# A change to a kernel

A Trainium2 kernel in Tile. Each change is traced through the code before it is run; then its result is given, and at the end why.

## The inputs

From the reference program:

~~~python
D_MODEL = 1024
BATCH = 1
SEQ = 1024
DEPTH = 1
DEC_BATCH = 8
DEC_SEQ = 1
PAST_LEN = 4096
PAGE_SIZE = 128
H_A = 4
DH_A = 64
DV_A = 2 * DH_A
D_A = H_A * DV_A
H_B = 8
P_B = 64
D_B = H_B * P_B
G_B = 2
N_B = 128
CONV_B = D_B + 2 * G_B * N_B
H_C = 4
DK_C = 128
DV_C = 128
D_C = H_C * DV_C
CONV_C = 2 * H_C * DK_C + D_C
CONV_W = 4
D_MIX = D_A + D_B + D_C
IN_SPLITS = (2 * H_A * DH_A, 2 * H_A * DH_A, D_A, CONV_B, H_B, CONV_C, H_C, H_C, D_MIX)
N_IN = sum(IN_SPLITS)
REL_BUCKETS = 32
REL_MAX_DIST = 128
Q_BLOCK = 128
CHUNK = 64
EPS = 1e-6
POOL_NUM = 5
POOL_DEN = 4
kernel_name = 'hybrid_diffattn_ssd_gdn_decoder_step'
~~~

The reference program's inputs, by name, type and shape:

~~~text
x_prompt: float32 [1, 1024, 1024]
x_sample: float32 [8, 1, 1024]
c_prompt: float32 [1, 1024]
c_sample: float32 [8, 1024]
cache_k: float32 [1, 320, 128, 4, 128]
cache_v: float32 [1, 320, 128, 4, 128]
state_ssm: float32 [1, 8, 8, 64, 128]
state_ssm_conv: float32 [1, 8, 3, 1024]
state_gdn: float32 [1, 8, 4, 128, 128]
state_gdn_conv: float32 [1, 8, 3, 1536]
page_table: int32 [8, 32]
w_ada: float32 [1, 1024, 3072]
b_ada: float32 [1, 3072]
w_in: float32 [1, 1024, 5648]
w_out: float32 [1, 1536, 1024]
rel_bias: float32 [32, 4]
attn_lambda: float32 [1, 4, 64]
attn_subln_g: float32 [1, 128]
ssm_conv_w: float32 [1, 4, 1024]
ssm_conv_b: float32 [1, 1024]
ssm_dt_bias: float32 [1, 8]
ssm_A_log: float32 [1, 8]
ssm_D: float32 [1, 8]
ssm_norm_g: float32 [1, 512]
gdn_conv_w: float32 [1, 4, 1536]
gdn_dt_bias: float32 [1, 4]
gdn_A_log: float32 [1, 4]
gdn_norm_g: float32 [1, 128]
final_norm_g: float32 [1024]
~~~

## The kernel

This version passes the check below. Parts that the changes do not touch are left out, as marked.

~~~python
import math
from contextlib import ExitStack, contextmanager
import concourse.bass as bass
import concourse.tile as tile
from concourse import bass_isa, mybir
from concourse.masks import make_identity
from concourse._compat import with_exitstack
F32 = mybir.dt.float32
F32R = mybir.dt.float32r
BF16 = mybir.dt.bfloat16
I32 = mybir.dt.int32
AF = mybir.ActivationFunctionType
# ... lines 13 to 16 left out
P = 128
D = 1024
T = 1024
NT = T // P
NS = 8
NTOK = T + NS
CH = 344
NPG = 32
NPOOL = 320
VB = 3
NA = 6
NH3 = 10
NAP = 14
KG0 = 2
KG1 = 2
KB = 3
SF = [0.05, 0.70]
OB = 100
OS = 0
# ... lines 36 to 43 stand in the diff
NU3 = 2
EX = 1
PQ = 4
NU = 12
NH = 11
EPS = 1e-6
NEG = -1.0e30
LAM_INIT = 0.8 - 0.6 * math.exp(0.0)
CQ, CK, CV, CX, CDT, CG, CB, CA, CZ = 0, 512, 1024, 1536, 2560, 2568, 4104, 4108, 4112
def rel_buckets():
    import numpy as np
    n = np.arange(256)
    large = 16 + (np.log(np.maximum(n, 1).astype(np.float32) / np.float32(16))
                  / np.float32(math.log(8.0)) * np.float32(16)).astype(np.int32)
    return [int(v) for v in np.where(n < 16, n, np.minimum(large, 31))]
def bl(ap, n):
    return ap.unsqueeze(len(ap.shape)).broadcast_to(list(ap.shape) + [n])
def bm(ap, n):
    return ap.unsqueeze(1).broadcast_to([ap.shape[0], n] + list(ap.shape[1:]))
@with_exitstack
def trunk_kernel(
    ctx, tc,
    x_prompt, x_sample, c_prompt, c_sample, cache_k, cache_v, state_ssm, state_ssm_conv,
    state_gdn, state_gdn_conv, page_table, w_ada, b_ada, w_in, w_out, rel_bias, attn_lambda,
# ... lines 68 to 71 left out
):
    nc = tc.nc
    V, S, G, TE, SP = nc.vector, nc.scalar, nc.gpsimd, nc.tensor, nc.sync
    const = ctx.enter_context(tc.tile_pool(name="const", bufs=1))
# ... lines 76 to 81 left out
    def psum_pools(**sizes):
        banks.close()
        PS.clear()
        for n, b in sizes.items():
            PS[n] = banks.enter_context(tc.tile_pool(name=n, bufs=b, space=PSUM))
    psum_pools(pj=2, pm=5)
    dr = ctx.enter_context(tc.tile_pool(name="dr", bufs=1, space=DRAM))
    top = ExitStack()
    kvs = [top.enter_context(tc.tile_pool(name="kvp", bufs=2))]
    hx = top.enter_context(tc.tile_pool(name="hx", bufs=16))
    wp = top.enter_context(tc.tile_pool(name="wp", bufs=4))
    LD, ST = SP, SP
# ... lines 94 to 101 left out
    def nm(s):
        uid[0] += 1
        return f"{s}_{uid[0]}"
    def unit(shape, dt=F32, n="u"):
        return up.tile(shape, dt, tag="u", name=nm(n))
    def half(shape=(P, 512), dt=F32, n="h"):
        return hp.tile(list(shape), dt, tag="h", name=nm(n))
    RING = {}
    rings = ["pm"]
    def bank(ring=None):
        r = ring or rings[-1]
        return PS[r].tile([P, 512], F32, tag="b", name=nm("b"))
    def small(shape, n, dt=F32, bufs=2):
        return sp.tile(shape, dt, tag=n, name=nm(n), bufs=bufs)
    def act(out, in_, func, bias=0.0, scale=1.0, accum=None):
        if accum is None:
            return S.activation(out, in_, func, bias=bias, scale=scale)
        return S.activation(out, in_, func, bias=bias, scale=scale, accum_out=accum)
    def tt(out, a, b, op):
        return V.tensor_tensor(out=out, in0=a, in1=b, op=op)
    def stt(out, a, s, b, op0, op1):
        return V.scalar_tensor_tensor(out=out, in0=a, scalar=s, in1=b, op0=op0, op1=op1)
    def rsqrt(out, ms, n):
# ... lines 125 to 127 left out
        act(out, t, AF.Exp, scale=-0.5)
        tt(t, out, out, ALU.mult)
        tt(t, t, ms, ALU.mult)
        V.tensor_scalar(out=t, in0=t, scalar1=-0.5, scalar2=1.5, op0=ALU.mult, op1=ALU.add)
        tt(out, out, t, ALU.mult)
    ident = const.tile([P, P], F32, name="ident")
# ... lines 134 to 137 left out
    G.memset(ones, 1.0)
    triu = const.tile([P, P], F32, name="triu")
    G.memset(triu, 1.0)
    G.affine_select(out=triu, in_=triu, pattern=[[1, P]], compare_op=ALU.is_ge, fill=0.0,
                    base=0, channel_multiplier=-1)
    mk = half([P, 2, 2, P], n="mk")
    G.memset(mk, 0.0)
    for c in range(2):
        for kd in range(2):
            G.affine_select(out=mk[:, c, kd], in_=mk[:, c, kd], pattern=[[1, P]], compare_op=ALU.is_ge,
# ... lines 148 to 152 left out
    NV = 110
    vrow = half([P, P], n="vrow")
    SP.dma_start(out=vrow[0:16], in_=b_ada[0, 0:2048].rearrange("(r p) -> r p", p=P))
    SP.dma_start(out=vrow[16:48], in_=ssm_conv_w[0].rearrange("i (t p) -> (i t) p", p=P))
    SP.dma_start(out=vrow[48:56], in_=ssm_conv_b[0].rearrange("(t p) -> t p", p=P))
    SP.dma_start(out=vrow[56:104], in_=gdn_conv_w[0].rearrange("i (t p) -> (i t) p", p=P))
    SP.dma_start(out=vrow[104:105], in_=attn_subln_g)
    SP.dma_start(out=vrow[105:109], in_=ssm_norm_g[0].rearrange("(t p) -> t p", p=P))
    SP.dma_start(out=vrow[109:110], in_=gdn_norm_g)
    pst = bank()
    TE.transpose(pst[:, 0:NV], vrow[0:NV, :], ident[0:NV, 0:NV])
    vec = const.tile([P, NV], F32, name="vec")
    V.tensor_copy(vec, pst[:, 0:NV])
    V.tensor_scalar_mul(vec[:, 104:105], vec[:, 104:105], 1.0 - LAM_INIT)
    mixd = dr.tile([NTOK, 3 * 512], F32, name="mixd")
    qfd = dr.tile([4, P, T], F32, name="qfd")
    kfd = dr.tile([4, P, T], F32, name="kfd")
    vd = dr.tile([T, 512], F32, name="vd")
    ycd = dr.tile([12, P, T], F32, name="ycd")
    yxd = dr.tile([8, P, T], F32, name="yxd")
    zfd = dr.tile([12, P, T], F32, name="zfd")
    gd = dr.tile([9, D], F32, name="gd")
# ... lines 175 to 178 left out
    def drive(*streams):
        st = [[g, float(total), 0.0] for g, total in streams]
        while st:
            s = min(st, key=lambda e: e[2] / e[1])
            try:
                rings.append(RING.get(s[0], rings[-1]))
                with boost(OFF.get(s[0], 0)):
                    s[2] += next(s[0])
            except StopIteration:
                st.remove(s)
            rings.pop()
    def take(g, amount):
        done = 0.0
        for c in g:
            done += c
            yield c
            if done >= amount:
                return
    def chain(*gs):
        for g in gs:
            yield from g
    def exp_ln_tables():
        tc.keep_in_program_order(S.preload_act_table_set("natural_log_exp_and_others"))
    c9 = unit([P, D], n="c9")
    SP.dma_start(out=c9[0:1, :], in_=c_prompt)
    SP.dma_start(out=c9[1:9, :], in_=c_sample)
    act(c9[0:9, :], c9[0:9, :], AF.Silu)
    exp_ln_tables()
    pst = bank()
    for k in range(8):
        TE.transpose(pst[:, k * 9:(k + 1) * 9], c9[0:9, k * P:(k + 1) * P], ident[0:9, 0:9])
    cT = const.tile([P, 8, 32], F32, name="cT")
# ... lines 211 to 239 stand in the diff
        r = P if t < NT else NS
        src = x_prompt[0, t * P:(t + 1) * P, :] if t < NT else x_sample.rearrange("b l d -> (b l) d")
        SP.dma_start(out=xt[0:r], in_=src)
        act(junk[0:r], xt[0:r], AF.Square, accum=ss[0:r, t:t + 1])
        xs_t.append(xt)
    def x_norm(a, b):
        V.tensor_scalar(out=ss[:, a:b], in0=ss[:, a:b], scalar1=1.0 / D, scalar2=EPS, op0=ALU.mult, op1=ALU.add)
        rsqrt(rst[:, a:b], ss[:, a:b], b - a)
# ... lines 248 to 281 stand in the diff
            w32 = wp.tile([P, 4, P], F32, tag="w32", name=nm("w32"), bufs=2)
# ... lines 283 to 305 stand in the diff
                    for a, b in ((hi, hh), (hi, hl), (lo, hh)):
                        TE.matmul(ps[:, 0:N], a, b[k][:, sl], start=(i == 0), stop=(i == 23))
# ... lines 308 to 314 stand in the diff
    a16 = const.tile([P, 16], F32, name="a16")
    spl = const.tile([P, 9, 16], F32, name="spl")
    lnb = const.tile([P, 9, 4], F32, name="lnb")
    beta = const.tile([P, 9, 4], F32, name="beta")
    dA = const.tile([P, 9, 16], F32, name="dA")
    gc = const.tile([P, 8, 16], F32, name="gc")
    gt = const.tile([P, 8, 16], F32, name="gt")
    egt = const.tile([P, 8, 16], F32, name="egt")
    egc = const.tile([P, 8, 16], F32, name="egc")
    dec = const.tile([P, 8, 16], F32, name="dec")
    tail = const.tile([P, 20, 11], F32, name="tail")
    w16 = const.tile([P, 8, 16], F32, name="w16")
    SP.dma_start(out=w16[:, :, 0:8], in_=w_in[0, :, CDT:CDT + 8].rearrange("(k p) c -> p k c", p=P))
    SP.dma_start(out=w16[:, :, 8:16], in_=w_in[0, :, CB:CB + 8].rearrange("(k p) c -> p k c", p=P))
    w16r = half([P, 8, 64], F32R, n="w16r")
    G.memset(w16r.bitcast(F32), 0.0)
    act(w16r[:, :, 0:16], w16, AF.Copy)
    tt(w16r[:, :, 32:48], w16, w16r[:, :, 0:16].bitcast(F32), ALU.subtract)
    b16 = const.tile([P, 16], F32, name="b16")
    G.memset(b16, 0.0)
    G.memset(a16, 0.0)
    SP.dma_start(out=b16[:, 0:8], in_=ssm_dt_bias.broadcast_to([P, 8]))
    SP.dma_start(out=b16[:, 12:16], in_=gdn_dt_bias.broadcast_to([P, 4]))
    SP.dma_start(out=a16[:, 0:8], in_=ssm_A_log.broadcast_to([P, 8]))
    SP.dma_start(out=a16[:, 12:16], in_=gdn_A_log.broadcast_to([P, 4]))
# ... lines 340 to 343 left out
    def small_cols():
        s16 = unit([64, NTOK], n="s16")
        for n in range(3):
            ps = bank("pj")
            sl = slice(n * CH, (n + 1) * CH)
            for k in range(8):
                TE.matmul(ps[0:64, 0:CH], w16r[:, k, :], hh[k][:, sl], start=(k == 0), stop=False)
                TE.matmul(ps[0:64, 0:CH], w16r[:, k, :], hl[k][:, sl], start=False, stop=(k == 7))
            S.copy(s16[:, sl], ps[0:64, 0:CH])
        pst = bank()
        for t in range(NT):
            TE.matmul(pst[:, t * 16:(t + 1) * 16], s16[:, t * P:(t + 1) * P], sel16, start=True, stop=True)
        TE.matmul(pst[0:NS, 128:144], s16[:, T:NTOK], sel16, start=True, stop=True, skip_group_check=True)
        X = half([P, 9, 16], n="X")
        G.memset(X[:, 8, :], 0.0)
# ... lines 359 to 362 left out
        act(Lp, Lp, AF.Exp, scale=-1.0)
        act(Lp, Lp, AF.Ln, bias=1.0)
        stt(spl, X, 0.0, Lp, ALU.max, ALU.add)
        stt(lnb, X[:, :, 8:12], 0.0, Lp[:, :, 8:12], ALU.min, ALU.subtract)
        act(beta, lnb, AF.Exp)
        tt(dA, spl, bm(a16, 9), ALU.mult)
        pst = bank()
# ... lines 370 to 375 left out
        tt(dec, gt, gc, ALU.subtract)
# ... lines 377 to 379 left out
        V.tensor_scalar(out=m, in0=m, scalar1=1.0 / w, scalar2=EPS, op0=ALU.mult, op1=ALU.add)
# ... lines 381 to 383 left out
    def finish_head(o, m, col):
        r = rms_scale(m, 8, P, P)
        tt(o, o, bl(r, P), ALU.mult)
        ST.dma_start(out=mixd[0:T, col:col + P].rearrange("(t p) c -> p t c", p=P), in_=o)
    def finish_sample(o, col):
# ... lines 389 to 392 left out
        V.tensor_reduce(out=m, in_=sq, axis=AX.X, op=ALU.add)
        r = rms_scale(m, 4, NS, P)
        tt(o3, o3, bl(r, P), ALU.mult)
        ST.dma_start(out=mixd[T:NTOK, col:col + 512], in_=o)
    al = half([P, 4, 64], n="al")
    SP.dma_start(out=al, in_=attn_lambda.broadcast_to([P, 4, 64]))
# ... lines 399 to 402 left out
    V.tensor_reduce(out=l2, in_=ltmp, axis=AX.X, op=ALU.add)
    act(l2, l2, AF.Exp)
    nlam = const.tile([P, 1], F32, name="nlam")
    tt(nlam, l2[:, 1:2], l2[:, 0:1], ALU.subtract)
    V.tensor_scalar_add(nlam, nlam, -LAM_INIT)
    rb = small([4, 32], "rb", bufs=1)
    with nc.allow_non_contiguous_dma(reason="128 elements of a bias table"):
        SP.dma_start(out=rb, in_=rel_bias.rearrange("b h -> h b"))
    V.tensor_scalar(out=rb, in0=rb, scalar1=rb[:, 31:32], scalar2=None, op0=ALU.subtract)
    rf = half([4, 384], n="rf")
    G.memset(rf, NEG)
# ... lines 414 to 420 left out
    SP.dma_start(out=relw, in_=rf.unsqueeze(1).broadcast_to([4, P, 384]))
    pst = bank()
# ... lines 423 to 428 left out
    def q_item(h):
        qt = [None]
        def sink(n, ps):
            if n == 0:
                qt[0] = unit([P, NTOK], n="qT")
            S.mul(qt[0][:, n * CH:(n + 1) * CH], ps, 0.125)
            if n == 2:
                V.tensor_copy(qkS[:, 0, h, :], qt[0][:, T:NTOK])
                S.dma_start(out=qfd[h], in_=qt[0][:, 0:T])
        return (CQ + h * P, sink, 0)
    def k_item(h):
        kt = [None]
        def sink(n, ps):
            if n == 0:
                kt[0] = unit([P, NTOK], n="kT")
            k = kt[0]
            S.copy(k[:, n * CH:(n + 1) * CH], ps)
            if n < 2:
                return
            V.tensor_copy(qkS[:, 1, h, :], k[:, T:NTOK])
            S.dma_start(out=kfd[h], in_=k[:, 0:T])
            for hf in range(2):
                pst = bank()
                for i in range(4):
                    t = 4 * hf + i
# ... lines 454 to 456 left out
                ST.dma_start(out=k_prompt[0, 0, hf * 512:(hf + 1) * 512, h, :].rearrange("(t p) d -> p t d", p=P), in_=ko)
        return (CK + h * P, sink, 0)
    def v_item(h):
        vt = [None]
        def sink(n, ps):
            if n == 0:
                vt[0] = unit([P, NTOK], n="vT")
            v = vt[0]
            S.copy(v[:, n * CH:(n + 1) * CH], ps)
            if n < 2:
                return
            V.tensor_copy(vSf[:, h, :], v[:, T:NTOK])
            for hf in range(2):
                pst = bank()
                for i in range(4):
                    t = 4 * hf + i
# ... lines 473 to 475 left out
                rows = slice(hf * 512, (hf + 1) * 512)
# ... lines 477 to 479 left out
    def sample_v():
        pst = bank()
        for h in range(4):
            TE.transpose(pst[0:NS, h * P:(h + 1) * P], vSf[:, h, :], ident)
        S.copy(vS, pst[0:NS, :])
# ... lines 485 to 487 left out
    def ahalf(shape, n):
        return ap_[0].tile(list(shape), F32, tag="a", name=nm(n))
    qms = []
    def q_load(h, j):
        t = qms[(h * (T // QC) + j) % len(qms)]
        for m in range(2):
            r_ = slice(64 * m, 64 * m + 64)
            LD.dma_start(out=t[r_, m], in_=qfd[h, r_, j * QC:(j + 1) * QC])
        return t
    def attn_load(h):
        kT = unit([P, T], n="kTh")
        LD.dma_start(out=kT, in_=kfd[h])
        vh = unit([P, 8, P], n="vh")
# ... lines 501 to 503 left out
    def attention_begin():
        bt = unit([P, 4, 256], n="bt")
# ... lines 506 to 508 left out
        bts.append(bt)
        for _ in range(3):
            t = half([P, 2, QC], n="qm")
            for m in range(2):
                G.memset(t[64 - 64 * m:128 - 64 * m, m], 0.0)
            qms.append(t)
# ... lines 515 to 523 left out
    def attn_head(h, q, kT, vh):
        o = unit([P, 8, P], n="oA")
        sm = small([P, 8], "sm")
        def scores(i):
# ... lines 528 to 532 left out
            for (a, b) in pieces:
                ca, cb = max(w0, a), min(L, b)
                if a < min(ca, b):
                    spans.append((a, min(ca, b), False))
                if ca < cb:
                    spans.append((ca, cb, True))
# ... lines 539 to 542 left out
            for m in range(2):
# ... lines 544 to 547 left out
                for j, (a, b, wb) in enumerate(spans):
                    pa0 = 512 if a >= 512 else 0
                    v = pst[pa0][:, a - pa0:b - pa0]
                    if wb:
                        V.tensor_tensor_reduce(out=v, in0=v, in1=bts[0][:, h, boff + a - w0:boff + b - w0], scale=1.0,
# ... lines 553 to 556 left out
                for j, (a, b) in enumerate(pieces):
                    e[m, a] = ahalf((P, 512), "e")[:, 0:b - a]
                    act(e[m, a], pst[a][:, 0:b - a], AF.Exp, bias=nmx[:, m:m + 1], accum=zz[:, m, j:j + 1])
# ... lines 560 to 570 left out
        def turn(i, e):
            wTs = []
            for j0 in range(0, i + 1, 4):
                nb = min(4, i + 1 - j0)
                pt = bank(RT)
# ... lines 576 to 578 left out
                S.copy(wT[:, 0:nb, :], pt[:, 0:nb * P].rearrange("p (j q) -> p j q", q=P))
                wTs.append(wT)
            return wTs
        def weigh(i, wTs, rz):
            po = bank(RT)
# ... lines 584 to 589 left out
        for i in range(NT + 2):
            if i < NT:
                cur = scores(i)
                if i % 2:
                    q.pop(0)
                    g = 4 * h + i // 2 + 2
                    if g < 16:
                        q.append(q_load(g // 4, g % 4))
# ... lines 598 to 609 left out
    G.memset(lsg, 1.0)
    V.tensor_copy(lsg[:, :, 1], nlam.broadcast_to([P, 4]))
    pt32 = const.tile([1, NS * NPG], I32, name="pt32")
    SP.dma_start(out=pt32, in_=page_table.rearrange("b n -> (b n)").unsqueeze(0))
    V.tensor_scalar(out=pt32, in0=pt32, scalar1=0, scalar2=NPOOL - 1, op0=ALU.max, op1=ALU.min)
    regs = {}
    rb0 = small([P, 2, 4], "rb0", bufs=1)
    SP.dma_start(out=rb0[:, 0], in_=rel_bias[0:1, :].broadcast_to([P, 4]))
    SP.dma_start(out=rb0[:, 1], in_=rel_bias[31:32, :].broadcast_to([P, 4]))
    tt(rb0[:, 0], rb0[:, 0], rb0[:, 1], ALU.subtract)
# ... lines 620 to 622 left out
    G.memset(wz, 0.0)
# ... lines 624 to 626 left out
    def sample_q():
        t = half([NS, 4, P], n="qN")
        qkN.append(t)
        pst = bank()
        for h in range(4):
            TE.transpose(pst[0:NS, h * P:(h + 1) * P], qkS[:, 0, h, :], ident)
        S.copy(t, pst[0:NS, :].rearrange("p (h d) -> p h d", d=P))
        SP.dma_start(out=qd, in_=t.rearrange("p h d -> p (h d)"))
    def sample_k():
        t = half([NS, 4, P], n="kN")
        pst = bank()
        for h in range(4):
            TE.transpose(pst[0:NS, h * P:(h + 1) * P], qkS[:, 1, h, :], ident)
        S.copy(t, pst[0:NS, :].rearrange("p (h d) -> p h d", d=P))
# ... lines 641 to 644 left out
        V.tensor_reduce(out=slf, in_=prod, axis=AX.X, op=ALU.add)
        tt(slf.rearrange("p (h m) -> p h m", m=2), slf.rearrange("p (h m) -> p h m", m=2), bl(rb0[0:NS, 0], 2), ALU.add)
        slfd = small([NS, NS, 8], "slfd", bufs=1)
        tt(slfd, bm(slf, NS), bl(ident[0:NS, 0:NS], 8), ALU.mult)
        pst = bank()
        TE.matmul(pst[:, 0:64], ones[0:NS, :], slfd, start=True, stop=True)
        V.tensor_copy(slfb, pst[:, 0:64].rearrange("p (b a) -> p b a", a=8))
    def page_numbers(src, i):
        with ExitStack() as es:
            if len(pages) >= PQ:
                es.enter_context(tc.issue_after(pages[-PQ].ins))
            _, r = nc.values_load_multi_w_load_instructions(
                pt32[0:1, i:i + 4], engines=[SP.engine], min_val=0, max_val=NPOOL - 1,
                skip_runtime_bounds_check_because="the page table is clamped to the pool when it is loaded")
        regs[src.tensor.name] = r
    def page(src, i, dst):
# ... lines 661 to 663 left out
        pages.append(SP.dma_start(out=dst, in_=src[0, bass.ds(r, 1)].rearrange("o p h d -> p (o h d)")))
    def k_pages(b, qb, lg, g):
        kt = kvs[0].tile([P, 2, 512], F32, tag="kt", name=nm("kt"), bufs=KB)
        for j in range(2):
            page(cache_k, b * NPG + 2 * g + j, kt[:, j, :])
        (G if g % KG[0] == KG[0] - 1 else V).tensor_tensor(out=kt, in0=kt, in1=bm(qb, 2), op=ALU.mult)
        V.tensor_reduce(out=lg[:, 2 * g:2 * g + 2, :], in_=kt.rearrange("p j (a d) -> p j a d", d=64), axis=AX.X, op=ALU.add)
    def page_softmax(b, lg):
        l31 = lg[:, NPG - 1, :].rearrange("p (h m) -> p h m", m=2)
        tt(l31, l31, bl(fb, 2), ALU.add)
        mx = small([P, 8], "smx")
        V.tensor_reduce(out=mx, in_=lg.rearrange("p g a -> p a g"), axis=AX.X, op=ALU.max)
        tt(mx, mx, slfb[:, b, :], ALU.max)
        pmx = small([P, 8], "spm")
        G.partition_all_reduce(pmx, mx, channels=P, reduce_op=bass_isa.ReduceOp.max)
        tt(lg, lg, bm(pmx, NPG), ALU.subtract)
        act(lg, lg, AF.Exp)
        es = small([P, 8], "ses")
        tt(es, slfb[:, b, :], pmx, ALU.subtract)
        act(es, es, AF.Exp)
        sm = small([P, 8], "ssm")
        V.tensor_reduce(out=sm, in_=lg.rearrange("p g a -> p a g"), axis=AX.X, op=ALU.add)
        tot = small([P, 8], "sto")
        G.partition_all_reduce(tot, sm, channels=P, reduce_op=bass_isa.ReduceOp.add)
# ... lines 688 to 692 left out
        if b > 0:
            G.memset(wz[:, :, 4 * b - 4:4 * b], 0.0)
# ... lines 695 to 699 left out
    def v_load(b, g):
        vt = kvs[0].tile([P, 2, 512], F32, tag="vt", name=nm("vt"), bufs=VB)
        for j in range(2):
            page(cache_v, b * NPG + 2 * g + j, vt[:, j, :])
        vq.append((b, g, vt))
    def v_mul():
        b, g, vt = vq.pop(0)
# ... lines 707 to 741 left out
        V.tensor_reduce(out=hm, in_=ident.rearrange("p (a h) -> p h a", h=4), axis=AX.X, op=ALU.add)
        sb = small([P, NS], "sb", bufs=1)
        V.tensor_reduce(out=sb, in_=ident.rearrange("p (j b h) -> p b j h", b=NS, h=4), axis=AX.XY, op=ALU.add)
        pvs = half(n="pvs")
        tt(pvs.rearrange("p (h d) -> p h d", d=P), pv.rearrange("p (h d) -> p h d", d=P), bl(hm, P), ALU.mult)
        pst = bank()
# ... lines 748 to 754 left out
        for y, bias, done in late_silu:
            act(y, y, AF.Silu, bias=bias)
        for y, bias, done in late_silu:
            done(y)
        late_silu.clear()
    def conv_item(c0, wb, ws, ti, tj, done, flush, silu_bias=0.0):
# ... lines 761 to 799 left out
    def ada_gate():
        psg = bank()
        for r in range(4):
            for kh in range(2):
                k = 4 * kh + r
                wa = unit([P, D], n="wg")
# ... lines 806 to 825 left out
    V.tensor_tensor(out=s16r, in0=ident[0:16, 0:8], in1=ident[0:16, 8:16], op=ALU.add)
# ... lines 827 to 832 left out
    def gdn_head(h):
# ... lines 834 to 838 left out
        for hf in range(2):
# ... lines 840 to 876 left out
        G.tensor_tensor(out=kN, in0=kN, in1=bl(fkd, P), op=ALU.mult)
# ... lines 878 to 882 left out
        pt = bank()
# ... lines 884 to 921 left out
        G.tensor_copy(out=U[:, 0:8], in_=eye8)
# ... lines 923 to 935 left out
        for hf in range(2):
# ... lines 937 to 941 left out
            for b in range(3):
                bsl = slice(32 * b, 32 * b + 32)
                o0 = 32 if b == 1 else 0
                S.copy(T64[bsl, cs, o0:o0 + 32], p3[bsl, :, bsl])
# ... lines 946 to 949 left out
        for c in range(8):
            cc = slice(c * 32, c * 32 + 32)
            TE.matmul(pA[32:64, cc], LT[0:32, c, 32:64], T64[0:32, c, 0:32], start=True, stop=True)
            TE.matmul(pB[96:128, cc], LT[64:96, c, 96:128], T64[64:96, c, 0:32], start=True, stop=True)
        S.copy(xs1[32:64], pA[32:64, 0:256].rearrange(v32, i=32))
        S.copy(xs1[96:128], pB[96:128, 0:256].rearrange(v32, i=32))
        yield 1.0
        pA, pB = bank(), bank()
        for c in range(8):
            cc = slice(c * 32, c * 32 + 32)
# ... lines 960 to 970 left out
        S.copy(xs2[64:128], pA[64:128, :].rearrange(v32, i=64))
# ... lines 972 to 977 left out
        u = unit([P, 8, P], n="gu")
        w = unit([P, 8, P], n="gw")
        for c2 in range(2):
            pu, pw = bank(), bank()
            for i in range(4):
                c, sl = 4 * c2 + i, slice(i * P, (i + 1) * P)
                TE.matmul(pu[:, sl], Uf[:, c, :], vb[:, c, :], start=True, stop=True)
                TE.matmul(pw[:, sl], kb[:, c, :], Uf[:, c, :], start=True, stop=True)
            S.copy(u[:, 4 * c2:4 * c2 + 4], pu.rearrange("p (c d) -> p c d", d=P))
            V.tensor_copy(w[:, 4 * c2:4 * c2 + 4], pw.rearrange("p (c d) -> p c d", d=P))
            yield 1.7
        o = unit([P, 8, P], n="oC")
        St = None
        for c in range(8):
            cs = slice(c * P, (c + 1) * P)
            ps = bank()
            vn = u[:, 0, :]
            if c > 0:
# ... lines 996 to 999 left out
                act(o[:, c, :], ps[:, P:256], AF.Copy, scale=f1[:, c:c + 1])
# ... lines 1001 to 1006 left out
            else:
                V.tensor_copy(Sn, ps[:, 256:384])
                S.copy(o[:, c, :], ps[:, 384:512])
            St = Sn
            yield 5.0
        S.dma_start(out=gdn_prompt[0, 0, h], in_=St)
        m = small([P, 8], "sm")
        for hf in range(2):
            sq = half([P, 4, P], n="sqo")
            act(sq, o[:, 4 * hf:4 * hf + 4], AF.Square)
            V.tensor_reduce(out=m[:, 4 * hf:4 * hf + 4], in_=sq, axis=AX.X, op=ALU.add)
# ... lines 1018 to 1021 left out
    SP.dma_start(out=dsk, in_=ssm_D.broadcast_to([P, 8]))
    use = {"half": half, "unit": unit}
    def hq(shape, n, dt=F32):
        return use["half"](shape, dt, n)
    def u3(shape, n):
        return use["unit"](shape, F32, n)
# ... lines 1028 to 1035 left out
    def ssd():
# ... lines 1037 to 1040 left out
        tt(nr[:, 1], gc[:, :, 0:8], nrr.bitcast(F32), ALU.subtract)
        pt = bank()
# ... lines 1043 to 1046 left out
        V.tensor_tensor(out=sel, in0=ident[:, 0:64], in1=ident[:, 64:128], op=ALU.add)
# ... lines 1048 to 1051 left out
        for c in range(8):
            cs = slice(c * P, (c + 1) * P)
# ... lines 1054 to 1062 left out
            tt(xdt, p8, bl(spl[:, c, 0:8], 64), ALU.mult)
            yv = hq([P, 8, 64], "yv")
            tt(yv, p8, bl(dsk, 64), ALU.mult)
            xe = hq([P, 8, 64], "xe")
            G.tensor_tensor(out=xe, in0=xdt, in1=bl(dec[:, c, 0:8], 64), op=ALU.mult)
# ... lines 1068 to 1072 left out
            S.copy(bg, pb.rearrange("p (g n) -> p g n", n=P))
            yield 2.0
            pd = bank()
            for g in range(2):
# ... lines 1077 to 1083 left out
                for i in range(4):
                    act(em[:, i], ex[:, i * P:(i + 1) * P], AF.Exp, bias=ngc[:, c, 4 * g + i:4 * g + i + 1])
# ... lines 1086 to 1096 left out
            if c > 0:
# ... lines 1098 to 1101 left out
                tt(yo, po.rearrange("p (h q) -> p h q", q=64), bl(egc[:, c, 0:8], 64), ALU.mult)
                G.tensor_tensor(out=yv, in0=yv, in1=yo, op=ALU.add)
                tt(hN, hT, bl(egt[:, c, 0:8], 64), ALU.mult)
                tt(hN, hN, n8, ALU.add)
            else:
                S.copy(hN, n8)
# ... lines 1108 to 1116 left out
        pt = bank()
        hf = hT.rearrange("p h q -> p (h q)")
        for t in range(4):
            TE.transpose(pt[:, t * P:(t + 1) * P], hf[:, t * P:(t + 1) * P], ident)
        ho = hq([P, 4, P], "ho")
        S.copy(ho, pt.rearrange("p (t n) -> p t n", n=P))
        ST.dma_start(out=ssm_prompt[0, 0].rearrange("h p n -> (h p) n").rearrange("(t q) n -> q t n", q=P), in_=ho)
    def conv_state(blocks):
        for b in blocks:
# ... lines 1126 to 1129 left out
            S.copy(tn, pt[0:11, :])
# ... lines 1131 to 1133 left out
    def conv_sample(state, base, n, wb, bias):
        out = const.tile([P, n, NS], F32, name=nm("cs"))
        cb = half([P, n, 24], n="cb")
        for j0 in range(0, n, 8):
            m = min(8, n - j0)
            st = unit([24, D], n="cst")
# ... lines 1140 to 1146 left out
        tt(out, tail[:, base:base + n, 3:11], bl(vec[:, wb + 3 * n:wb + 4 * n], NS), ALU.mult)
        for i in range(3):
            tt(tmp, c4[:, :, :, i], bl(vec[:, wb + i * n:wb + (i + 1) * n], NS), ALU.mult)
            tt(out, out, tmp, ALU.add)
        if bias is not None:
            tt(out, out, bl(vec[:, bias:bias + n], NS), ALU.add)
        act(out, out, AF.Silu)
        return out
    def ssd_sample(xb):
# ... lines 1156 to 1158 left out
        for j, src in enumerate((spl[0:NS, 8, 0:8], edA, dsk[0:NS])):
            xw = hq([NS, 8, 64], "xw")
            V.tensor_copy(xw, bl(src, 64))
# ... lines 1162 to 1169 left out
        pt = bank()
# ... lines 1171 to 1173 left out
        SP.dma_start(out=bcd.rearrange("b x g n -> (b x g) n"), in_=bcr)
# ... lines 1175 to 1177 left out
        for q in range(4):
# ... lines 1179 to 1182 left out
            for b in range(2):
                tmp = hq([P, 4, P], "stm")
                G.tensor_tensor(out=st[:, b], in0=st[:, b], in1=bl(ex[:, 1, :, 2 * q + b], P), op=ALU.mult)
                for g in range(2):
                    tt(tmp[:, 2 * g:2 * g + 2, :], bm(bc[:, g, b, :], 2), bl(xdt[:, 2 * g:2 * g + 2, 2 * q + b], P), ALU.mult)
# ... lines 1188 to 1198 left out
        ssd_row.append(yS)
    ssd_row = []
    def ssd_sample_out():
        pt = bank()
# ... lines 1203 to 1205 left out
        S.copy(oS, pt[0:NS, :])
        ssd_norm(oS, NS)
        ST.dma_start(out=mixd[T:NTOK, 512:1024], in_=oS)
        yield 1.0
    def gdn_sample_step(qk):
        pt = bank()
# ... lines 1212 to 1214 left out
        S.copy(R, pt[0:32, 0:384].rearrange("p (j d) -> p j d", d=P))
# ... lines 1216 to 1218 left out
        V.tensor_reduce(out=m, in_=sq, axis=AX.X, op=ALU.add)
# ... lines 1220 to 1222 left out
        V.tensor_scalar(out=R[:, 0, :], in0=R[:, 0, :], scalar1=rr[:, 0:1], scalar2=128.0 ** -0.5, op0=ALU.mult, op1=ALU.mult)
# ... lines 1224 to 1227 left out
        pt = bank()
# ... lines 1229 to 1232 left out
        V.tensor_reduce(out=hm, in_=ident[0:32, 0:32].rearrange("p (h b) -> p h b", b=NS), axis=AX.X, op=ALU.add)
# ... lines 1234 to 1236 left out
        V.tensor_reduce(out=bgr, in_=b2, axis=AX.X, op=ALU.add)
        act(bgr[:, 1:2], bgr[:, 1:2], AF.Exp)
        be = small([32, 1], "gbe", bufs=1)
# ... lines 1240 to 1243 left out
        pt = bank()
# ... lines 1245 to 1250 left out
        pt = bank()
# ... lines 1252 to 1256 left out
        for b2_ in range(2):
            pw = bank()
            for hh_ in range(2):
# ... lines 1260 to 1262 left out
                for b in range(NS):
                    cc, sl = b % 4, (hh_ * 2 + b // 4) * P
                    TE.matmul(pw[32 * cc:32 * cc + 2, sl:sl + P], WQ[:, h * NS + b, :], s[:, b, :], start=True, stop=True)
            ws = hq([P, 512], "gws")
            for cc in range(4):
                S.copy(ws[32 * cc:32 * cc + 2, :], pw[32 * cc:32 * cc + 2, :])
            for cc in range(4):
                for j in range(2):
                    SP.dma_start(out=wr[16 * b2_ + cc:16 * b2_ + 16:4, j, :],
                                 in_=ws[32 * cc + j:32 * cc + j + 1].rearrange("p (a v) -> p a v", v=P))
            yield 3.0
        vn = hq([32, P], "gvn")
        stt(vn, R[:, 2, :], bgr[:, 0:1], wr[:, 0, :], ALU.mult, ALU.subtract)
# ... lines 1276 to 1278 left out
        V.tensor_reduce(out=qkd, in_=pq, axis=AX.X, op=ALU.add)
# ... lines 1280 to 1282 left out
        for h in range(4):
            SP.dma_start(out=oS[:, h * P:(h + 1) * P], in_=o[h * NS:(h + 1) * NS, :])
        finish_sample(oS, 1024)
        yield 1.5
        for h in range(4):
            s = u3([P, NS, P], "gs1")
            LD.dma_start(out=s, in_=state_gdn[0, :, h].rearrange("b k v -> k b v"))
            for g in range(2):
                gsl = slice(4 * g, 4 * g + 4)
                G.tensor_tensor(out=s[:, gsl], in0=s[:, gsl], in1=bl(egb[:, h * NS + 4 * g:h * NS + 4 * g + 4], P), op=ALU.mult)
                vd_ = hq([32, 4, P], "gvd")
                j0 = h * NS + 4 * g
                tt(vd_, bm(vn, 4), bl(ident[0:32, j0:j0 + 4], P), ALU.mult)
# ... lines 1296 to 1301 left out
    def w_out_load(n):
        for kt in range(len(woh), n):
            gcol = 104 if kt < 4 else (105 + kt - 4 if kt < 8 else 109)
            gv = vec[:, gcol:gcol + 1]
            hi, lo = (unit([P, D], F32R, n="wo") if kt >= 10 else wpool[0].tile([P, D], F32R, tag="wo", name=nm("wo")) for _ in range(2))
            w32 = unit([P, D], n="wo32")
            LD.dma_start(out=w32, in_=w_out[0, kt * P:(kt + 1) * P, :])
            act(hi, w32, AF.Copy, scale=gv)
            stt(lo, w32, gv, hi.bitcast(F32), ALU.mult, ALU.subtract)
            woh.append(hi)
            wol.append(lo)
            yield 1.0
    S_ALL = NS * (16 * 2.4 + 16 * 0.5 + 4.0) + 1.0
    def run(g):
        for _ in g:
            pass
    def g_item(h, j):
        def done(y):
            graw.setdefault(h, []).append(y)
        return conv_item(CG + 512 * j + h * P, 56, 12, 4 * j + h, 8 + 4 * j + h, done, j == 2)
    def x_item(i):
        def done(y):
            S.dma_start(out=yxd[i], in_=y)
        return conv_item(CX + i * P, 16, 8, i, i, done, i % 2 == 1, vec[:, 48 + i:49 + i])
    groups = [
        [q_item(h) for h in range(4)],
        [k_item(h) for h in range(4)],
        [g_item(0, j) for j in range(3)],
        [v_item(h) for h in range(4)] + [g_item(1, j) for j in range(3)]
        + [x_item(i) for i in range(4)] + [g_item(2, j) for j in range(3)]
        + [x_item(i) for i in range(4, 8)] + [g_item(3, j) for j in range(3)]
        + [z_item(j, True) for j in range(4, 8)] + [z_item(j, False) for j in (0, 1, 2, 3, 8, 9, 10, 11)],
    ]
    fg = proj_fm([i for g in groups for i in g], EX)
    def items(n):
        return take(fg, 10.5 * len(groups[n]) - 0.1)
    def pages_of(f):
        return take(smp, f * S_ALL), f * S_ALL
    def gdn_all():
        for h in range(4):
# ... lines 1342 to 1348 stand in the diff
    sample_k()
    cs_out = {}
    drive((items(2), 31.5), pages_of(SF[0]))
    back = chain(gdn_all(), ssd())
    B_ALL = 4 * GDN_ALL + 44.5
    n0 = 0
    for n1 in (11, 22, 33 - NL, 33):
        f = (n1 - n0) / 33
        if n1 == 33:
            attention_begin()
        tb = take(back, GF * f * B_ALL)
        OFF[tb] = OB
        ps = pages_of(SF[1] * f)
        OFF[ps[0]] = OS
        drive((take(fg, 10.5 * (n1 - n0) - (0.1 if n1 < 33 else -9)), 10.5 * (n1 - n0)), (tb, GF * f * B_ALL), ps, *([(ada_gate(), 6.0)] if n1 == 22 else []))
        n0 = n1
    sample_v()
    cs_out["ssm"] = conv_sample(state_ssm_conv, 0, 8, 16, 48)
    cs_out["gdn"] = conv_sample(state_gdn_conv, 8, 12, 56, None)
    run(fg)
# ... lines 1369 to 1371 left out
    wpool.append(top.enter_context(tc.tile_pool(name="woa", bufs=NA)))
    kvs[0] = btop.enter_context(tc.tile_pool(name="kvb", bufs=2))
    u3p = btop.enter_context(tc.tile_pool(name="u3p", bufs=NU3))
    h3p = btop.enter_context(tc.tile_pool(name="h3p", bufs=NH3))
    ap_.append(btop.enter_context(tc.tile_pool(name="ap", bufs=NAP)))
    use["half"] = lambda shape, dt, n: h3p.tile(list(shape), dt, tag="h3", name=nm(n))
    use["unit"] = lambda shape, dt, n: u3p.tile(shape, dt, tag="u3", name=nm(n))
# ... lines 1379 to 1386 left out
    KG.pop(0)
    psum_pools(**PSB)
    sts = [(attention(), 4 * (0.45 * 36 + 0.42 * 28 + 3.4)), (back, (1 - GF) * B_ALL), (singles(), 30.0),
           (smp, (1 - sum(SF)) * S_ALL), (w_out_load(NA // 2), NA / 2 if NA else 1)]
    for (g, _), r, p in zip(sts, (RA, RB, RS, RO, RO), PA):
# ... lines 1392 to 1395 left out
    psum_pools(pj=2, pm=5)
    wpool[0] = top.enter_context(tc.tile_pool(name="wob", bufs=20 - NA))
    mp = top.enter_context(tc.tile_pool(name="mp", bufs=5))
    def row(n):
        return unit([P, D], n=n)
    run(w_out_load(12))
    gate = unit([P, D], n="gate")
    LD.dma_start(out=gate, in_=gd[0:1, :].broadcast_to([P, D]))
    fg = unit([P, D], n="fg")
    LD.dma_start(out=fg, in_=final_norm_g.unsqueeze(0).broadcast_to([P, D]))
    def dve_rms_scale(m, p):
        V.tensor_scalar(out=m, in0=m, scalar1=1.0 / D, scalar2=EPS, op0=ALU.mult, op1=ALU.add)
        r = small([P, 1], "rn_r")[0:p]
        w = small([P, 1], "rn_w")[0:p]
        V.tensor_scalar(out=r.bitcast(I32), in0=m.bitcast(I32), scalar1=1, scalar2=None, op0=ALU.logical_shift_right)
        V.tensor_scalar(out=r.bitcast(I32), in0=r.bitcast(I32), scalar1=-1, scalar2=0x5f3759df, op0=ALU.mult, op1=ALU.add)
        for _ in range(3):
# ... lines 1413 to 1417 left out
    def final(y, p, xsrc, dst):
# ... lines 1419 to 1424 left out
        stt(y, y, r, fg[0:p], ALU.mult, ALU.mult)
        ST.dma_start(out=dst, in_=y)
    def split_mix(pt, zt):
        p3 = pt.rearrange("p (k r) -> p k r", r=P)
        hi = mp.tile([P, 4, P], F32R, tag="mh", name=nm("mh"))
        lo = mp.tile([P, 4, P], F32R, tag="ml", name=nm("ml"))
# ... lines 1431 to 1434 left out
        S.copy(hi, p3)
        (V if zt is None else G).tensor_tensor(out=lo, in0=p3, in1=hi.bitcast(F32), op=ALU.subtract)
        return hi, lo
    def tile_out(t):
        rows = slice(t * P, (t + 1) * P)
        mT = []
        for br in range(3):
# ... lines 1442 to 1451 left out
            mT.append(split_mix(pt, zt))
        return mT
    def tile_proj(t, mT):
        rows = slice(t * P, (t + 1) * P)
        y = row("y")
        for nb in range(2):
            ns = slice(nb * 512, (nb + 1) * 512)
            ps = bank("pj")
            i = 0
            for kt in range(12):
                m = mT[kt // 4]
                for a, w in ((0, woh), (1, woh), (0, wol)):
                    TE.matmul(ps, m[a][:, kt % 4, :], w[kt][:, ns], start=(i == 0), stop=(i == 35))
# ... lines 1465 to 1467 left out
    def sample_out():
        pt = bank()
        for br in range(3):
            om = half([P, 512], n="omS")[0:NS]
            LD.dma_start(out=om, in_=mixd[T:NTOK, br * 512:(br + 1) * 512])
            for i in range(4):
                kt = 4 * br + i
                TE.transpose(pt[:, kt * NS:(kt + 1) * NS], om[:, i * P:(i + 1) * P], ident[0:NS, 0:NS])
        mS = unit([P, 12, 64], F32R, n="mSr")
        G.memset(mS.bitcast(F32), 0.0)
# ... lines 1478 to 1485 left out
        tt(mS[:, :, 32:32 + NS], m32, mS[:, :, 0:NS].bitcast(F32), ALU.subtract)
# ... lines 1487 to 1489 left out
        for nb in range(2):
            ns = slice(nb * 512, (nb + 1) * 512)
            ps = bank("pj")
            for kt in range(12):
                for i, w in enumerate((woh, wol)):
                    TE.matmul(ps[0:64], mS[:, kt, :], w[kt][:, ns], start=(kt == 0 and i == 0), stop=(kt == 11 and i == 1))
            t8 = half([NS, 512], n="t8")
            S.copy(t8, ps[32:40, :])
# ... lines 1498 to 1509 left out
_INS = ['x_prompt', 'x_sample', 'c_prompt', 'c_sample', 'cache_k', 'cache_v', 'state_ssm', 'state_ssm_conv',
        'state_gdn', 'state_gdn_conv', 'page_table', 'w_ada', 'b_ada', 'w_in', 'w_out', 'rel_bias', 'attn_lambda',
# ... lines 1512 to 1518 left out
def kernel(**inputs):
# ... lines 1520 to 1526 left out
    for name in _INS:
        a = _np.ascontiguousarray(inputs[name])
        arrays[f"in_{name}_dram"] = a
        args.append(nc.dram_tensor(f"in_{name}_dram", a.shape, _mybir.dt.from_np(a.dtype), kind="ExternalInput").ap())
    for i, (shape, dtype) in enumerate(_OUTS):
        dt = _mybir.dt.from_np(_np.dtype(dtype))
        args.append(nc.dram_tensor(f"out_{i}_dram", shape, dt, kind="ExternalOutput").ap())
# ... lines 1534 to 1537 left out
~~~

## The check

Each version is built for the chip and then run in the instruction-level simulator with its race detector on. The run must end, and the outputs must be finite and agree with the reference within bounds. A version can fail by a data race, a semaphore race, a deadlock, NaN or inf, wrong values, a read of memory that it has not written, or a refusal by the build. The simulator fills memory that was never written with NaN and refuses most reads of bytes that still belong to an earlier tile. Tile gives a tile its slot at its first write; tiles of one tag take their slots in the order in which the code first writes them, while other ready work may be reordered; a deadlock over slots is found when the kernel is built.

## Change 1, to the kernel above

~~~diff
--- before.py
+++ after.py
@@ -36,8 +36,10 @@
 OE = 0
 GF = 0.75
 NL = 4
-RA, RT, RB, RS, RO = "pm", "pm", "pj", "pm", "pm"
-PSB = {"pj": 2, "pm": 5}
+LEAD = 5
+WB = 3
+RA, RT, RB, RS, RO = "ps", "pt", "pj", "pj", "pj"
+PSB = {"pj": 3, "ps": 3, "pt": 1}
 PA = [0, 0, 0, 0, 0]
 W1 = 6.0
 W2 = 6.0
@@ -211,29 +213,33 @@
     G.memset(cT, 0.0)
     V.tensor_copy(cT[:, :, 0:9], pst[:, 0:72].rearrange("p (k r) -> p k r", r=9))
     modT = const.tile([P, 2, 8, 9], F32, name="modT")
+    shT, scT = modT[:, 0], modT[:, 1]
     ss = const.tile([P, 9], F32, name="ss")
     G.memset(ss, 1.0)
     rst = const.tile([P, 9], F32, name="rst")
     xs_t = []
-    def ada_half(hf):
+    def ada_load(q, tile):
+        was = []
+        for k0 in range(0, 8, 2):
+            wa = tile()[:, 0:D].rearrange("p (k s c) -> p k s c", k=2, s=2)
+            SP.dma_start(out=wa, in_=w_ada[0, k0 * P:(k0 + 2) * P, 0:2048].rearrange(
+                "(k p) (s f c) -> p f k s c", p=P, s=2, f=4)[:, q])
+            was.append(wa)
+        return was
+    def ada_mod(q, was):
         ps = bank()
         for k in range(8):
-            wa = hx.tile([P, NTOK], F32, tag="hx", name=nm("wa"))[:, 0:D].rearrange("p (s c) -> p s c", s=2)
-            SP.dma_start(out=wa, in_=w_ada[0, k * P:(k + 1) * P, 0:2048].rearrange("p (s f c) -> p f s c", s=2, f=2)[:, hf])
-            for q in range(4):
-                TE.matmul(ps[32 * q:32 * q + 32, 0:256], cT[:, k, :], wa[:, q // 2, (q % 2) * 256:(q % 2) * 256 + 256],
+            for r in range(4):
+                TE.matmul(ps[32 * r:32 * r + 32, 0:P], cT[:, k, :], was[k // 2][:, k % 2, r // 2, (r % 2) * P:(r % 2 + 1) * P],
                           start=(k == 0), stop=(k == 7))
-        modS = half([P, 256], n="modS")
-        V.tensor_copy(modS, ps[:, 0:256])
+        modS = half([P, P], n="modS")
+        V.tensor_copy(modS, ps[:, 0:P])
         pt = bank()
-        for i in range(2):
-            TE.transpose(pt[:, i * P:(i + 1) * P], modS[:, i * P:(i + 1) * P], ident)
-        for q in range(4):
-            k0 = hf * 4 + (q % 2) * 2
-            tt(modT[:, q // 2, k0:k0 + 2], pt[:, 0:256].rearrange("p (i r) -> p i r", r=P)[:, :, 32 * q:32 * q + 9],
-               bl(vec[:, (q // 2) * 8 + k0:(q // 2) * 8 + k0 + 2], 9), ALU.add)
-        V.tensor_scalar_add(modT[:, 1, hf * 4:hf * 4 + 4], modT[:, 1, hf * 4:hf * 4 + 4], 1.0)
-    shT, scT = modT[:, 0], modT[:, 1]
+        TE.transpose(pt[:, 0:P], modS, ident)
+        ks = slice(2 * q, 2 * q + 2)
+        tt(modT[:, :, ks], pt[:, 0:P].rearrange("p (s i r) -> p s i r", s=2, r=32)[:, :, :, 0:9],
+           bl(vec[:, 0:16].rearrange("p (s k) -> p s k", s=2)[:, :, ks], 9), ALU.add)
+        V.tensor_scalar_add(scT[:, ks], scT[:, ks], 1.0)
     junk = unit([P, D], n="junk")
     def x_load(t):
         xt = unit([P, D], n="xt")
@@ -248,34 +254,49 @@
         for t in range(a, b):
             r = P if t < NT else NS
             V.tensor_scalar_mul(xs_t[t][0:r], xs_t[t][0:r], rst[0:r, t:t + 1])
-    ada_half(0)
+    def hx_tile():
+        return hx.tile([P, NTOK], F32, tag="hx", name=nm("hx"))
+    xT = [hx_tile() for _ in range(8)]
     for t in range(NT + 1):
         x_load(t)
-        if t == 3:
-            x_norm(0, 4)
-    x_norm(4, 9)
-    ada_half(1)
-    hh = [hx.tile([P, NTOK], F32R, tag="hx", name=nm("hh")) for _ in range(8)]
-    hl = [hx.tile([P, NTOK], F32R, tag="hx", name=nm("hl")) for _ in range(8)]
-    for k in range(8):
-        for hf in range(2):
+    adas = [ada_load(q, hx_tile if q < 2 else lambda: unit([P, D], n="wa")) for q in range(2)]
+    xsT = half([P, 8, NS], n="xsT")
+    for hf in range(2):
+        x_norm(4 * hf, 4 * hf + 4 + hf)
+        for k in range(8):
             pst = bank()
             for i in range(4):
                 TE.transpose(pst[:, i * P:(i + 1) * P], xs_t[4 * hf + i][:, k * P:(k + 1) * P], ident)
-            h32 = half(n="h32")
-            act(h32, pst, AF.Identity, bias=shT[:, k, 0:1], scale=scT[:, k, 0:1])
             sl = slice(hf * 512, hf * 512 + 512)
-            V.tensor_copy(hh[k][:, sl], h32)
-            (V if hf else G).tensor_tensor(out=hl[k][:, sl], in0=h32, in1=hh[k][:, sl].bitcast(F32), op=ALU.subtract)
+            if k % 2:
+                S.copy(xT[k][:, sl], pst)
+            else:
+                V.tensor_copy(xT[k][:, sl], pst)
     pst = bank()
     for k in range(8):
         TE.transpose(pst[:, k * NS:(k + 1) * NS], xs_t[NT][0:NS, k * P:(k + 1) * P], ident[0:NS, 0:NS])
-    hs32 = half([P, 8, NS], n="hs32")
-    tt(hs32, pst[:, 0:64].rearrange("p (k r) -> p k r", r=NS), scT[:, :, 1:9], ALU.mult)
-    tt(hs32, hs32, shT[:, :, 1:9], ALU.add)
-    for k in range(8):
-        V.tensor_copy(hh[k][:, T:NTOK], hs32[:, k])
-        tt(hl[k][:, T:NTOK], hs32[:, k], hh[k][:, T:NTOK].bitcast(F32), ALU.subtract)
+    V.tensor_copy(xsT, pst[:, 0:64].rearrange("p (k r) -> p k r", r=NS))
+    adas += [ada_load(q, lambda: unit([P, D], n="wa")) for q in range(2, 4)]
+    hh, hl = [], []
+    def h_make(q):
+        ada_mod(q, adas[q])
+        adas[q] = None
+        ks = slice(2 * q, 2 * q + 2)
+        hs = half([P, 2, NS], n="hs")
+        tt(hs, xsT[:, ks], scT[:, ks, 1:9], ALU.mult)
+        tt(hs, hs, shT[:, ks, 1:9], ALU.add)
+        for k in range(2 * q, 2 * q + 2):
+            x = xT[k]
+            h, l = (hx.tile([P, NTOK], F32R, tag="hx", name=nm("hh")) for _ in range(2))
+            V.tensor_copy(x[:, T:NTOK], hs[:, k % 2])
+            for sl in (slice(0, 512), slice(512, T)):
+                V.tensor_scalar(out=x[:, sl], in0=x[:, sl], scalar1=scT[:, k, 0:1], scalar2=shT[:, k, 0:1], op0=ALU.mult, op1=ALU.add)
+            for sl in (slice(0, CH), slice(CH, 2 * CH), slice(2 * CH, NTOK)):
+                S.copy(h[:, sl], x[:, sl])
+                G.tensor_tensor(out=l[:, sl], in0=x[:, sl], in1=h[:, sl].bitcast(F32), op=ALU.subtract)
+            xT[k] = None
+            hh.append(h)
+            hl.append(l)
     def w_load(c0):
         r = []
         for k0 in (0, 4):
@@ -283,23 +304,51 @@
             S.dma_start(out=w32, in_=w_in[0, k0 * P:(k0 + 4) * P, c0:c0 + P].rearrange("(k p) c -> p k c", p=P))
             r.append(w32)
         return r
-    def w_split(w32):
-        hi = wp.tile([P, 4, P], F32R, tag="whi", name=nm("whi"), bufs=3)
-        lo = wp.tile([P, 4, P], F32R, tag="wlo", name=nm("wlo"), bufs=3)
+    def w_split(w32, into=None):
+        hi, lo = into or w_tiles()
         act(hi, w32, AF.Copy)
         G.tensor_tensor(out=lo, in0=w32, in1=hi.bitcast(F32), op=ALU.subtract)
         return [(hi[:, k], lo[:, k]) for k in range(4)]
+    def w_tiles():
+        hi = wp.tile([P, 4, P], F32R, tag="whi", name=nm("whi"), bufs=WB)
+        lo = wp.tile([P, 4, P], F32R, tag="wlo", name=nm("wlo"), bufs=WB)
+        return hi, lo
     def proj_fm(items, extra=0):
-        raw = w_load(items[0][0])
-        w = w_split(raw[0]) + w_split(raw[1])
+        def cols(n, halo):
+            h0 = halo if n else 0
+            N = CH + h0 + (h0 & 1)
+            return N, h0, slice((n + 1) * CH - N, (n + 1) * CH)
+        def split(raw):
+            return w_split(raw[0]) + w_split(raw[1])
+        ws = [split(w_load(items[0][0]))]
+        if LEAD > 3:
+            both = [kvs[0].tile([P, 8, P], F32R, tag="kt", name=nm("wk"), bufs=KB) for _ in range(2)]
+            ws.append([])
+            for i, r in enumerate(w_load(items[1][0])):
+                ws[1] += w_split(r, [t[:, 4 * i:4 * i + 4] for t in both])
+        ps = [bank("pj" if i < 2 else "pm") for i in range(LEAD)]
+        for k in range(8):
+            for i in range(LEAD):
+                N, h0, sl = cols(i % 3, items[i // 3][2])
+                hi, lo = ws[i // 3][k]
+                for e, (a, b) in enumerate(((hi, hh), (hi, hl), (lo, hh))):
+                    TE.matmul(ps[i][:, 0:N], a, b[k][:, sl], start=(k == 0 and e == 0), stop=(k == 7 and e == 2))
+            if k % 2 and k < 7:
+                yield 3.5 * LEAD / 4
+        for i in range(LEAD):
+            N, h0, sl = cols(i % 3, items[i // 3][2])
+            items[i // 3][1](i % 3, ps[i][:, N - CH - h0:N])
+        yield 3.5 * LEAD / 4
+        ps = ws[:-1] = []
+        w = ws.pop()
         for j, (c0, sink, halo) in enumerate(items):
+            if 3 * j + 2 < LEAD:
+                continue
             raw = w_load(items[j + 1][0]) if j + 1 < len(items) else []
             wn = []
-            for n in range(3):
+            for n in range(LEAD % 3 if j == LEAD // 3 else 0, 3):
                 ps = bank() if (3 * j + n) % 4 < extra else bank("pj")
-                h0 = halo if n else 0
-                N = CH + h0 + (h0 & 1)
-                sl = slice((n + 1) * CH - N, (n + 1) * CH)
+                N, h0, sl = cols(n, halo)
                 i = 0
                 for k in range(8):
                     hi, lo = w[k]
@@ -308,7 +357,10 @@
                         i += 1
                 with boost(OE):
                     sink(n, ps[:, N - CH - h0:N])
-                if n < 2 and raw:
+                if n == 2:
+                    for r in raw[len(wn) // 4:]:
+                        wn += w_split(r)
+                elif raw:
                     wn += w_split(raw[n])
                 yield 3.5
             w = wn
@@ -1342,7 +1394,10 @@
             while len(graw.get(h, ())) < 3:
                 yield 0.5
             yield from gdn_head(h)
-    run(items(0))
+    for q in range(4):
+        h_make(q)
+        next(fg)
+    run(take(fg, 10.5 * 4 - 3.5 * LEAD - 0.1))
     sample_q()
     smp = sample_attention()
     drive((chain(items(1), small_cols()), 52.0), (take(smp, 16 * 2.4 - 0.1), 40.0))
~~~

### Trace

1. Hunks in order.
- Constants: `LEAD = 5`, `WB = 3`; late PSUM pools become pj=3, ps=3, pt=1 (7 banks, as before); rings RA=ps, RT=pt, RB/RS/RO=pj.
- `ada_half` becomes `ada_load` and `ada_mod` per quarter q: four `wa` tiles from tag hx or u, two "pm" banks, `modS`, `modT[:, :, 2q:2q+2]`.
- x path: eight F32 `xT` tiles in tag hx (16 slots), `adas[0:2]` in hx, `adas[2:4]` in tag u (`NU = 12`), `xsT`; `h_make(q)` creates `hh`, `hl` two k at a time.
- `w_split` takes `into`; `proj_fm` gets a lead phase with five open PSUM groups (2 pj, 3 pm) and two tiles `both` in tag kt.
- Main loop: skip of lead chunks, new split rule.
- Driver: `h_make(q); next(fg)` four times, then `take(fg, 24.4)`.

2. `ada_load` and `ada_mod` indices. The source view is `p f k s c` with c = 2048/(2·4) = 256; `[:, q]` gives [128, 2, 2, 256], matching `wa` (1024 = 2·2·256). Column = s·1024 + q·256 + c, so features k = 2q, 2q+1. Matmul r reads s = r//2, half r%2, writes partitions 32r..32r+32, columns 0:128. Four groups share a bank in different quadrants; the Trainium skill, "PSUM — Partial Sum Buffer", states that such groups are independent. After the transpose, column 32r+j with r = 2s+i matches `p (s i r)`. The bias `vec[:, 0:16]` as (s k) holds `b_ada` row s·8+k. Values agree. The DMA has three free dimensions of 1 KiB runs with the partition in dim 0.

3. Do the hx slots suffice at the start? First writes in code order: `adas[0]` (4), `adas[1]` (4) by DMA, then `xT[0..7]` in the hf=0 copies. Total 16 of 16. None of these needs a release, so all are granted.

4. Tag u at the start: `c9`, `junk`, nine `xt` = 11, with `c9` released after its transposes. `adas[2]`, `adas[3]` need 8 more. `junk` and the `xt` release after the Squares and transposes, which need only "pm" banks and the `xT` slots of step 3. They are then freed, and 8 ≤ 12. `w_out`, `s16` and `qT` come later. The page does not print lines 76 to 81 with the pool itself.

5. hx through `h_make`. 
- q=0: `ada_mod(0)` reads four `wa`, 4 slots free. h0, l0, h1, l1 take 4; `xT[0]`, `xT[1]` release: 2 free.
- q=1: `ada_mod(1)` frees 4: 6 free; takes 4, releases 2: 4 free.
- q=2: `wa` in tag u; h4, l4, h5, l5 take 4; releases 2: 2 free.
- q=3: h6, l6 take 2; `xT[6]` releases: 1 free. h7 takes it with `S.copy(h[:, 0:344])`: 0 free. `l` for k=7 is first written by `G.tensor_tensor(out=l[:, sl], in0=x[:, sl], ...)` and needs a slot.

6. Is a slot available for l7? Count the live tiles then: h0..h7 = 8, l0..l6 = 7, `xT[7]` = 1, total 16. l7 would be the 17th. `xT[7]` releases only after its last reader, and that reader is the same GpSimd subtract that writes l7. The `hh`/`hl` tiles are read by `b[k][:, sl]` in every projection item through the last, and those groups need `hl[7]` as well, so none releases earlier.

7. Cross-check of step 5's arithmetic. After q=0: xT 6, wa 4, h/l 4 = 14. After q=1: xT 4, h/l 8 = 12. After q=2: xT 2, h/l 12 = 14; during it the peak is 4+8+2 = 14 at k=4, then 3+10+2 = 15 at k=5. q=3: k=6 peaks at 2+12+2 = 16, falls to 15; k=7 needs 1+14+2 = 17. The pool line is `hx = top.enter_context(tc.tile_pool(name="hx", bufs=16))`, untouched by the diff, and `hx_tile()` and the `h, l` line both use `tag="hx"` with no `bufs` of their own. The earlier version held exactly 16 `hh`/`hl` and staged through `h32` in tag h, so 16 was its full need. Here the write of l7 waits for a release which waits for that write: a cycle on every schedule.

8. PSUM in the lead phase. `ps[0:2]` hold both pj banks and `ps[2:5]` three of five pm banks across `h_make(1..3)`. `ada_mod` needs `ps` then `pt`, two banks, and each releases inside the call. 3+2 = 5 fits. Each lead group owns a bank with `start=(k == 0 and e == 0)`.

9. Yields. k=1, 3, 5 yield, matching `next(fg)` for q = 0, 1, 2; the fourth `next` runs k=6, 7 and the sinks. `hh[k]` exists in the list before each use.

10. Weight tags. `ws[0]` uses 2 of 3 whi and wlo slots. `w32` has 2 slots and each releases after its split. `both` uses 2 of `KB = 3` kt slots, 8·128·4 = 4096 bytes each, equal to the [P, 2, 512] F32 tile. `into` gives hi = `both[0][:, 4i:4i+4]`, lo = `both[1][...]`, all eight k written before reading.

11. Main loop. `ps = ws[:-1] = []` leaves `ws[1]`, popped to `w`. j=0: 2 < 5, skipped. j=1: n starts at 5%3 = 2; `raw[0:]` splits both halves for item 2, at a point where item 0's slots are free. j=2: n=0, 1 split one half each, n=2 takes `raw[2:]`, empty. Last j: `raw` empty. The sinks for item 1 run n=0, 1 in the lead and n=2 at j=1, in order. Remaining chunks of group 0: 1+3+3 = 7, 24.5 ≥ 24.4 at the seventh yield.

12. Operands. `S.copy` and `V.tensor_copy` read PSUM; the GpSimd subtract touches SBUF only. `x[:, T:NTOK]` is written from `hs` before the third slice 688:1032 reads it; `xsT` is written before `h_make`. `x_norm(0,4)` and `x_norm(4,9)` cover all nine tiles.

13. Late pools. With ps=3, pt=1 and three streams sharing pj=3, a bank cycle is possible; lines that take banks in `scores` and `ssd` are left out, so this is not decided here.

14. Weighing. The hx count of steps 6 and 7 gives 17 live tiles against 16 slots, independent of schedule, and comes before any late-phase bank question. Indices and values in the other hunks hold. The forecast is a deadlock over hx slots at the first write of `hl[7]`, found when the kernel is built.

Verdict before the run: it deadlocks (chance of passing: 4 in 100).

### Result

The version deadlocked.

~~~text
DeadlockException: Deadlock detected!
Tile kt_155_1172 (needed by I-1173, InstDMACopy from kernel.py::716) is waiting for a slot of tag 'kt' of pool 'kvp' (bufs=3); all of that tag's slots are held by kt_154_1158, wk_82_550, wk_83_551.
Tile b_119_890 (needed by I-891, InstMatmult from kernel.py::356) is waiting for a slot of tag 'b' of pool 'pj' (bufs=2); all of that tag's slots are held by b_86_560, b_87_561.
Tile whi_128_957 (needed by I-959, InstActivation from kernel.py::120) is waiting for a slot of tag 'whi' of pool 'wp' (bufs=3); all of that tag's slots are held by whi_120_918, whi_122_922, whi_80_546.
Tile w32_134_1019 (needed by I-1020, InstDMACopy from kernel.py::304) is waiting for a slot of tag 'w32' of pool 'wp' (bufs=2); all of that tag's slots are held by w32_124_926, w32_125_928.
Tile hh_114_837 (needed by I-842, InstTensorTensor from kernel.py::296) is waiting for a slot of tag 'hx' of pool 'hx' (bufs=16); all of that tag's slots are held by hh_103_731, hh_104_732, hh_105_742, hh_106_743, hh_111_825, hh_112_826, hh_113_836, hh_72_516, hh_73_517, hh_74_527, hh_75_528, hh_95_637, hh_96_638, hh_97_648, hh_98_649, hx_14_171.
If the tiles on a line above must be live at the same time, raise bufs= for their tag or give some of them another tag.
  line 1589, in kernel: with _tile.TileContext(nc, schedule_with_timeline_sim=True) as tc:
~~~

## Trying a fix

Steps 6 and 7 found this: `hh_114` is `l` for k=7, refused while fifteen `hh` tiles and `hx_14`, which is `xT[7]`, hold all 16 slots. A repair must keep one tile out of tag hx; `xT[7]` fits tag u, which already serves [P, NTOK] tiles.

~~~diff
--- before.py
+++ after.py
@@ -257,5 +257,5 @@
     def hx_tile():
         return hx.tile([P, NTOK], F32, tag="hx", name=nm("hx"))
-    xT = [hx_tile() for _ in range(8)]
+    xT = [hx_tile() for _ in range(7)] + [unit([P, NTOK], n="xT")]
     for t in range(NT + 1):
         x_load(t)
~~~

Tag hx then peaks at 14 + 2 = 16 for k=7. Tag u holds `junk`, nine `xt` and `xT[7]`, 11 of 12 after `c9`; later eight `wa` and `xT[7]` make 9, and no `qT` is needed before the lead sinks. The `kt`, `pj`, `whi` and `w32` waits should clear with it. The main risk is a bank cycle in the late pools, hidden until now and resting on lines left out. Chance of passing: 77 in 100.

The patched version was refused by the build.

~~~text
ValueError: Unable to balance aps with more than 3 dims for APs hx_24_199 and in_w_ada_dram with shapes [128, 4, 1, 256] and [128, 2, 2, 256]; aps [[1032, 128], [256, 4], [1, 1], [1, 256]] and [[3072, 128], [393216, 2], [1024, 2], [1, 256]]
  Generated at kernel.py:225
  line 1589, in kernel: with _tile.TileContext(nc, schedule_with_timeline_sim=True) as tc:
~~~

### A second try, on top of the first

The first fault is gone: the message names no slot, and a refusal that it hid now shows. It is about the `wa` load in `ada_load`. The destination `hx_24_199` is contiguous over 1024 elements, but the `w_ada` source steps [393216, 2] for k, [1024, 2] for s and [1, 256] for c, besides [3072, 128] for the partition. That is four dims, and no two of them merge, since 2·1024 is not 393216. The destination therefore has to be cut to match, and the build balances at most three. Step 2 was wrong to accept that DMA. The change set it off by loading two k per transfer; the earlier `ada_half` loaded one k, with dims p, s, c. A repair must issue one DMA per k into `wa[:, j]`, which keeps the quartering and the tiles.

~~~diff
--- before.py
+++ after.py
@@ -223,6 +223,7 @@
         for k0 in range(0, 8, 2):
             wa = tile()[:, 0:D].rearrange("p (k s c) -> p k s c", k=2, s=2)
-            SP.dma_start(out=wa, in_=w_ada[0, k0 * P:(k0 + 2) * P, 0:2048].rearrange(
-                "(k p) (s f c) -> p f k s c", p=P, s=2, f=4)[:, q])
+            for j in range(2):
+                SP.dma_start(out=wa[:, j], in_=w_ada[0, (k0 + j) * P:(k0 + j + 1) * P, 0:2048].rearrange(
+                    "p (s f c) -> p f s c", s=2, f=4)[:, q])
             was.append(wa)
         return was
~~~

Each DMA now has three dims on both sides, [128, 2, 256], the form that `ada_half` used. `wa[:, 0]` and `wa[:, 1]` together write all 1024 columns that the matmuls read, and the order of first writes and the slot counts stay as they were. The build passed the slot stage with these tiles. What remains is a refusal of another operand, such as the `tt` into `modT` with three free dims, or a fault seen only in the simulator. Chance of passing: 84 in 100.

The patched version passed the check.

The run confirms both edits together, though not on a chip. They cure both faults, and the late banks form no cycle. The 16 loads of `ada_load` become 32. In the first try, "A repair must keep one tile out of tag hx" is too strong, since the first message also names a larger `bufs`; whether SBUF has room for a 17th slot is not shown. "no two of them merge" holds only in that order: 128·3072 = 393216, but the partition comes first. "must issue one DMA per k" is too strong, since one per s also leaves three dims. "the form that `ada_half` used" had [128, 2, 512].

## Why change 1 failed

Tiles of one tag that must be live together cannot outnumber `bufs`, and a source tile does not release before the instruction that reads it and first writes its result. The rule comes from the code and the first message. The earlier kernel held exactly 16 `hh`/`hl` tiles in tag hx and staged through `h32` in tag h, so no source took a slot there while the results were made.

The second rule comes from the second message: the build must be able to match the two sides of a DMA with at most three dims, the partition among them. A destination that is contiguous does not help when the source steps through k, s and c apart, because with the partition the source then has four dims that do not merge. The earlier `ada_half` kept to three by loading one k per transfer. The two faults are independent: moving a tile to another tag changes no access pattern, and splitting the DMA adds no tile.

On a chip. The build stops while the instructions are being ordered, so no program exists and nothing reaches a chip.

The trace in hindsight. Steps 6 and 7 decided the first fault, and their count of 17 live tiles against 16 slots holds. Step 4 holds too, with `xT[7]` added to tag u: the patched version builds. It rested on left-out pool lines. Step 2 has the indices and values right, but it accepted a DMA whose dims it had counted: three free ones and the partition make four, and the build refused it. Step 14 then missed this second fault with "Indices and values in the other hunks hold", which is true of values and does not reach what the build accepts. Step 13 left the late banks open. The patched version keeps pj=3, ps=3, pt=1 and passes, so no bank cycle arises there. It also keeps the lead phase and weight tags of steps 8 to 11.

To carry over. When staging tiles are moved into a tag whose slots end up fully held by long-lived results, count the live tiles at the last conversion. A source tile that is read by the instruction that first writes its result needs a slot of its own at that moment. For a DMA, count the partition with the free dims on each side, after merging the dims that merge there.
